# A change to a kernel

A Trainium2 kernel in Tile. Each change is traced through the code before it is run; then its result is given, and at the end why.

## The inputs

From the reference program:

~~~python
D_MODEL = 1024
BATCH = 1
SEQ = 256
DEPTH = 1
CHUNK = 64
MIX_WIDTH = D_MODEL
CONV_WIDTH = MIX_WIDTH // 2
CONV_KSIZE = 31
RW_WIDTH = MIX_WIDTH - CONV_WIDTH
RW_HEAD_DIM = 64
RW_HEADS = RW_WIDTH // RW_HEAD_DIM
LORA_W = 64
LORA_A = 64
LORA_G = 128
RW_PROJ = 3 * RW_WIDTH + LORA_W + LORA_A + LORA_G
IN_PROJ = 2 * CONV_WIDTH + RW_PROJ
PEER_HEADS = 8
PEER_NKEYS = 128
PEER_TOPK = 16
PEER_QDIM = 256
PEER_N_EXPERTS = PEER_NKEYS * PEER_NKEYS
PEER_TOKEN_BLOCK = 128
ALPHA = (2.0 * DEPTH) ** 0.25
BETA = (8.0 * DEPTH) ** -0.25
LN_EPS = 1e-5
GN_EPS = 64e-5
MEM_LEN = 256
HEAD_DIM = 64
EPS = 1e-6
CONV_CH = D_MODEL // 4
MOBA_WIDTH = D_MODEL // 2
N_MOBA_HEADS = MOBA_WIDTH // HEAD_DIM
GLA_WIDTH = D_MODEL // 4
N_GLA_HEADS = 4
GLA_DV = GLA_WIDTH // N_GLA_HEADS
GLA_DK = GLA_DV // 2
GLA_KEY_WIDTH = N_GLA_HEADS * GLA_DK
GLA_GATE_RANK = 16
GLA_GATE_NORMALIZER = 16.0
GLA_CHUNK = 64
MOBA_BLOCK = 256
MOBA_TOPK = 3
MOBA_QCHUNK = 32
CONV_K = 3
N_XATTN_HEADS = 4
def setup_inputs(seed=0):
    out = dict(first_inputs(seed))
    for name, value in second_inputs(seed + 1).items():
        if name != "x":
            out[name + "_2"] = value
    return out
def setup_inputs(seed=0):
    import zlib
    import numpy as np
    out = dict(_drawn_inputs(seed))
    spreads = {}
    factors = {'cond_b': 3.762,
     'conv_b': 6.8,
     'conv_ln_g': 8.0,
     'conv_ln_b': 8.0,
     'rw_w2': 8.0,
     'rw_a0': 8.0,
     'rw_kk': 8.0,
     'rw_ka': 7.241,
     'rw_rk': 3.635,
     'rw_lnx_g': 8.0,
     'rw_lnx_b': 8.0,
     'sc_conv_b_2': 6.086,
     'gla_b_gate_2': 8.0,
     'gla_norm_g_2': 3.992,
     'norm_xattn_g_2': 8.0,
     'norm_mem_g_2': 7.272,
     'ffn_conv_b_2': 23.459,
     'norm_ffn_g_2': 8.0}
    for name, (base, spread) in spreads.items():
        noise = np.random.default_rng([zlib.crc32(name.encode()), seed]).standard_normal(out[name].shape)
        drawn = base * np.exp(spread * noise) if base else spread * noise
        out[name] = __import__('jax').numpy.asarray(drawn.astype(out[name].dtype))
    for name, factor in factors.items():
        out[name] = (out[name] * factor).astype(out[name].dtype)
    return out
~~~

## The kernel

This version passes the check below. Parts that the changes do not touch are left out, as marked.

~~~python
import math
from contextlib import ExitStack
import numpy as np
import concourse.bass as bass
import concourse.tile as tile
from concourse import mybir
from concourse._compat import with_exitstack
F32 = mybir.dt.float32
F32R = mybir.dt.float32r
BF16 = mybir.dt.bfloat16
F16 = mybir.dt.float16
U32 = mybir.dt.uint32
AF = mybir.ActivationFunctionType
OP = mybir.AluOpType
AX = mybir.AxisListType
P = 128
T = 256
D = 1024
KC = 8
ALPHA = 2.0 ** 0.25
LN_EPS = 1e-5
GN_EPS = 64e-5
EPS = 1e-6
RES_EPS = LN_EPS / ALPHA**2
NEXP = 128
NFF = 2752
NZA = 74
NTK = 18
W2_ORDER = (0, 4, 1, 5, 2, 6, 3, 7, 24, 19, 18, 8, 9, 10, 11, 20, 21, 22, 23, 14, 15, 16, 17, 12, 13)
WO2_ORDER = (6, 7, 2, 3, 4, 5, 0, 1)
COLS = [
    ("c", 8), ("cond_b", 48), ("mu_shift", 14), ("conv_w", 124), ("conv_b", 4), ("conv_ln_g", 4),
    ("conv_ln_b", 4), ("rw_a0", 4), ("rw_kk", 4), ("rw_ka", 4), ("rw_rk", 4), ("rw_lnx_g", 4),
    ("rw_lnx_b", 4), ("ln1_g", 8), ("ln1_b", 8), ("ln2_g", 8), ("ln2_b", 8),
    ("norm_mix_g_2", 8), ("norm_xattn_g_2", 8), ("norm_mem_g_2", 8), ("norm_ffn_g_2", 8),
# ... lines 36 to 43 left out
NCOL = _o
C64 = -math.exp(-0.5)
def _consts():
    i = np.arange(P)
    parts = {}
    parts["ident"] = np.eye(P)
    parts["ones"] = np.ones((P, P))
    parts["bones"] = (i[:, None] // 64 == i[None, :] // 64) * 1.0
    mid = (i[:, None] < 64) * 1.0
    inc = (i[:, None] <= i[None, :]) * 1.0
    tri = np.concatenate([-mid, inc - mid, mid], 1)
    parts["tri_w"] = tri * np.float32(C64)
    parts["tri_g"] = tri / 16.0
    parts["msk"] = np.concatenate([i[:, None] < i[None, :], i[:, None] <= i[None, :]], 1) * 1.0
    parts["hblk"] = (i[:, None] // 32 == np.arange(T)[None, :] // 64) * 1.0
    lv = []
    for n in (1, 2, 4, 8, 16, 32, 64):
        a, b = i[:, None], i[None, :]
        lv.append((a // (2 * n) == b // (2 * n)) & (b % (2 * n) >= n) & (a % (2 * n) < n))
    parts["lvl"] = np.concatenate(lv, 1) * 1.0
    parts["eps"] = np.broadcast_to(np.array([LN_EPS, GN_EPS, EPS, RES_EPS])[None, :], (P, 4))
    parts["iota"] = np.broadcast_to(i[None, :], (P, P)) * 1.0
    parts["iota16"] = np.broadcast_to(np.arange(16)[None, :], (P, 16)) * 1.0
    tt = np.concatenate([i, i + P])
    rel = np.arange(T)[None, :] - tt[:, None]
    rel = np.where(rel <= 0, rel, -1.0e9)
    parts["rel"] = np.concatenate([rel[:P, :P], rel[P:]], 1)
    group = {"ident": 0, "ones": 0, "bones": 0, "eps": 0, "tri_w": 1, "msk": 1, "lvl": 1, "iota": 2, "iota16": 2}
    off, arrs = {}, ([], [], [], [])
    for k, v in parts.items():
        w = group.get(k, 3)
        off[k] = (w, sum(a.shape[1] for a in arrs[w]), v.shape[1])
        arrs[w].append(v.astype(np.float32))
    return off, [np.ascontiguousarray(np.concatenate(a, 1)) for a in arrs]
CONST_OFF, CONST = _consts()
def _col(v):
    v = np.asarray(v).reshape(-1)
    return v.reshape(-1, P).T
def _blocks(w):
    k, n = w.shape
    return np.ascontiguousarray(w.reshape(k // P, P, n // P, P).transpose(2, 1, 0, 3).reshape(n // P, P, k))
def _host(i):
    i = {k: np.asarray(v) for k, v in i.items()}
    a = {}
    a["xT"] = np.ascontiguousarray(i["x"][0].T.reshape(KC, P, T).transpose(1, 0, 2))
    a["memT"] = np.ascontiguousarray(i["mem_2"][0].T.reshape(KC, P, T).transpose(1, 0, 2))
    a["c_row"] = np.ascontiguousarray(np.broadcast_to(i["c"], (P, D)))
    fcw, fcb = i["ffn_conv_w_2"][0], i["ffn_conv_b_2"][0]
    order = np.concatenate([np.arange(0, 21 * P), np.arange(NFF, NFF + 21 * P), np.arange(21 * P, NFF), np.arange(NFF + 21 * P, 2 * NFF)])
    src = {
        "conv_w": i["conv_w"].reshape(31, 4, P).transpose(1, 0, 2).reshape(-1),
        "sc_conv_w_2": i["sc_conv_w_2"][0].reshape(3, 2, P).transpose(1, 0, 2).reshape(-1),
        "gla_norm_g_2": np.concatenate([i["gla_norm_g_2"][0], i["gla_norm_g_2"][0]]),
        "ffn_conv_w_2": fcw[:, order].reshape(3, 43, P).transpose(1, 0, 2).reshape(-1),
        "ffn_conv_b_2": fcb[order],
    }
    a["cols"] = np.ascontiguousarray(np.concatenate([_col(src.get(n, i[n])) for n, _ in COLS], 1))
    a["consts0"], a["consts1"], a["consts2"], a["consts3"] = CONST
    pairs = [j for b in range(8) for j in (b, 8 + b)] + list(range(16, 48))
    a["cond"] = i["cond_w"].T.reshape(48, P, D)[pairs].transpose(1, 0, 2)
    w = i["w_in"]
    wr = w[:, 1024:]
    cv = [_blocks(w[:, n * P : (n + 1) * P]) for b in (2, 3, 0) for n in (4 + b, b)]
    head = np.concatenate([wr[:, 1536:], wr[:, 512:1024], w[:, 5 * P : 6 * P], w[:, P : 2 * P]], 1)
    a["w_in"] = np.concatenate([head.reshape(KC, P, D), _blocks(wr[:, :512]), _blocks(wr[:, 1024:1536])] + cv, 0)
    a["w2"] = np.concatenate([i["rw_w2"], i["rw_w0"][None, :]], 0)
    a["a2"] = np.ascontiguousarray(i["rw_a2"])
    a["g2"] = np.ascontiguousarray(i["rw_g2"])
# ... lines 112 to 126 left out
    wd = i["ffn_w_down_2"][0]
    a["w_down"] = np.concatenate([wd, wd[21 * P:]], 0).reshape(22, P, D)
    return {k: np.ascontiguousarray(v) for k, v in a.items()}
def r3(ap, b):
    return ap.rearrange("p (b t) -> p b t", b=b)
@with_exitstack
def body(ctx: ExitStack, tc: tile.TileContext, A: dict, out: bass.AP):
    nc = tc.nc
    pe, act, dve, pool, sp = nc.tensor, nc.scalar, nc.vector, nc.gpsimd, nc.sync
    cp = ctx.enter_context(tc.tile_pool(name="cp", bufs=1))
    wp = ctx.enter_context(tc.tile_pool(name="wp", bufs=1))
    pp = ctx.enter_context(tc.tile_pool(name="pp", bufs=8, space=bass.MemoryType.PSUM))
    def bank(name="bk"):
        return pp.tile([P, 512], F32, tag="bk", name=name)
    cols = cp.tile([P, NCOL], F32, name="cols")
    cst = [cp.tile(CONST[0].shape, F32, name="cst0"), None, cp.tile(CONST[2].shape, F32, name="cst2"), None]
    def col(name, j=0, n=1):
        o = COL0[name] + j
        return cols[:, o : o + n]
    def con(name):
        w, o, n = CONST_OFF[name]
        return cst[w][:, o : o + n]
    xres = cp.tile([P, KC, T], F32, name="xres")
# ... lines 150 to 153 left out
    ident, ones, bones = con("ident"), con("ones"), con("bones")
    mod = cp.tile([P, 48], F32, name="mod")
    omu = cp.tile([P, 14], F32, name="omu")
    def wraw(src):
        t = wp.tile([P, D], F32, tag="wraw", name="wraw", bufs=3)
        sp.dma_start(t, src)
        return t
    def wsplit(raw, sub=None):
        hi = wp.tile([P, D], F32R, tag="whi", name="whi", bufs=3)
        lo = wp.tile([P, D], F32R, tag="wlo", name="wlo", bufs=3)
        act.activation(hi, raw, AF.Copy)
        (sub or dve).tensor_tensor(lo, raw, hi, op=OP.subtract)
        return hi, lo
    def wload(src, sub=None):
        return wsplit(wraw(src), sub)
    def mm3(wh, wl, job):
        for k, (o, ahi, alo, first, last) in enumerate(job):
            w = wh[:, k * P : (k + 1) * P]
            pe.matmul(o, w, ahi, start=first, stop=False)
            pe.matmul(o, w, alo, start=False, stop=False)
        for k, (o, ahi, alo, first, last) in enumerate(job):
            pe.matmul(o, wl[:, k * P : (k + 1) * P], ahi, start=False, stop=last)
# ... lines 176 to 185 left out
    def ahead():
        key = next(seq)
        if key:
            n, j = key
            cur.append((key, wload(A[n][j], pool if j % 2 and (n == "wq" or n == "u" and j < 2 * NTK) else dve)))
    def take(key):
        got, w = cur.pop(0)
        assert got == key, (got, key)
        return w
    def project(n, j, o, ahi, alo):
        mm3(*take((n, j)), [(o, ahi[:, k], alo[:, k], k == 0, k == KC - 1) for k in range(KC)])
        ahead()
    def kjob(acc, ahi, alo, first, last):
        return [(accv(acc, b), ahi, alo, first and b % 2 == 0, last and b % 2 == 1) for b in range(KC)]
    def project_k(n, j, acc, ahi, alo, first, last):
        mm3(*take((n, j)), kjob(acc, ahi, alo, first, last))
        ahead()
    def accv(acc, b):
        return acc[b // 2][:, (b % 2) * T : (b % 2) * T + T]
    def rms_split(x3, gname, hi, lo, sq, b):
        g = col(gname, b)
        act.activation(hi[:, b], x3[:, b], AF.Copy, scale=g)
        dve.scalar_tensor_tensor(lo[:, b], x3[:, b], g, hi[:, b], op0=OP.mult, op1=OP.subtract)
        act.activation(sq[:, b], x3[:, b], AF.Square)
    def rms_scale(sq, rs):
        ps = bank()
        colsum(ps[:, :T], ones, sq, KC)
        rsqrt_(rs, ps[:, :T], 1.0 / D, EPS)
    def evac(dst, ps, rs):
        dve.tensor_tensor(dst, ps, rs, op=OP.mult)
    def hs(h):
        return slice((h % 2) * 64, (h % 2) * 64 + 64)
    def asplit(hi, lo, x):
        act.activation(hi, x, AF.Copy)
        dve.tensor_tensor(lo, x, hi, op=OP.subtract)
    def bc(ap, n):
        return ap[:, None, :].to_broadcast([P, n, ap.shape[-1]])
    EPSC = {LN_EPS: 0, GN_EPS: 1, EPS: 2, RES_EPS: 3}
    def rsqrt_(o, src, scale, eps):
        e = con("eps")[:, EPSC[eps] : EPSC[eps] + 1] if eps else 0.0
        act.activation(o, src, AF.Ln, scale=scale, bias=e)
        act.activation(o, o, AF.Exp, scale=-0.5)
    def colsum(o, lhs, x3, n):
        for b in range(n):
            pe.matmul(o, lhs, x3[:, b], start=b == 0, stop=b == n - 1)
    def layer_norm(pl, x3, xc, sq, n, nm, eps=LN_EPS):
        ps = bank()
        colsum(ps[:, :T], ones, x3, n)
        mean = pl.tile([P, T], F32, tag="ln_mean", name=f"mean_{nm}")
        act.activation(mean, ps[:, :T], AF.Copy, scale=1.0 / (n * P))
        ps2 = bank()
        for b in range(n):
            dve.tensor_tensor(xc[:, b], x3[:, b], mean, op=OP.subtract)
            act.activation(sq[:, b], xc[:, b], AF.Square)
            pe.matmul(ps2[:, :T], ones, sq[:, b], start=b == 0, stop=b == n - 1)
        rstd = pl.tile([P, T], F32, tag="ln_rstd", name=f"rstd_{nm}")
        rsqrt_(rstd, ps2[:, :T], 1.0 / (n * P), eps)
        return rstd
    def modmul(w, b, c_row, junk):
        dve.scalar_tensor_tensor(junk, w, 1.0, c_row, op0=OP.mult, op1=OP.mult, accum_out=mod[:, b : b + 1])
    def modblk(b, c_row, junk):
        modmul(wraw(A["cond"][:, b]), b, c_row, junk)
    def modfin(b0, n, one):
        m = mod[:, b0 : b0 + n]
        if one:
            dve.scalar_tensor_tensor(m, m, 1.0, col("cond_b", b0, n), op0=OP.add, op1=OP.add)
        else:
            dve.tensor_tensor(m, m, col("cond_b", b0, n), op=OP.add)
    dr = ctx.enter_context(tc.tile_pool(name="dr", bufs=1, space=bass.MemoryType.DRAM))
    xk_d = dr.tile([P, 2, T], F32, name="xk_d")
    xv_d = dr.tile([P, 2, T], F32, name="xv_d")
    c0 = ExitStack()
    ph0 = c0.enter_context(tc.tile_pool(name="ph0", bufs=1))
    with ExitStack() as c1:
        pa = c1.enter_context(tc.tile_pool(name="pa", bufs=1))
        def tl(shape, name, tag=None, dt=F32, bufs=1):
            return (ph0 if tag in ("X3", "X4") else pa).tile(shape, dt, tag=tag or name, name=name, bufs=bufs)
        c_row = tl([P, D], "c_row")
        sp.dma_start(c_row, A["c_row"])
        act.activation(c_row, c_row, AF.Silu)
        junk = tl([P, D], "junk", dt=BF16)
        cw4 = tl([P, 4, D], "cw", "AR")
        pair, raws = [], []
        def pair_load():
            k = len(pair)
            src = A["cond"][:, 2 * k : 2 * k + 2]
            if k < 4:
# ... lines 273 to 288 left out
        for _ in range(KC):
# ... lines 290 to 297 left out
        def keep_warm(n):
            ps = bank("warm")
            for _ in range(n):
                pe.matmul(ps, zw[:, 0:P], zw, start=True, stop=True)
# ... lines 302 to 309 left out
        ps = bank()
# ... lines 311 to 314 left out
        ps = bank()
# ... lines 316 to 325 left out
        def mods(b):
            modmul(pair[b][0], b, c_row, junk)
            modmul(pair[b][1], 8 + b, c_row, junk)
            modfin(b, 1, False)
            modfin(8 + b, 1, True)
        mods(0)
        for b in range(KC):
            dve.tensor_tensor(xc[:, b], xc[:, b], rstd, op=OP.mult)
            act.activation(xc[:, b], xc[:, b], AF.Identity, scale=mod[:, 8 + b : 9 + b], bias=mod[:, b : b + 1])
            for k, (o, x, _, first, last) in enumerate(kjob(acc, xc[:, b], None, b == 0, b == KC - 1)):
                pe.matmul(o, raws[b][:, k * P : (k + 1) * P], x, start=first, stop=last)
            if b + 1 < KC:
                mods(b + 1)
            asplit(ahi[:, b], alo[:, b], xc[:, b])
        pool.tensor_scalar(omu, col("mu_shift", 0, 14), -1.0, 1.0, op0=OP.mult, op1=OP.add)
        sp.dma_start(w2, A["w2"])
        sp.dma_start(a2[64:P, :], A["a2"])
        ahead()
        ahead()
        sp.dma_start(cst[1], A["consts1"])
        sp.dma_start(g2, A["g2"])
        sp.dma_start(cst[2], A["consts2"])
        ug = tl([P, 4, 30 + T], "ug")
        yc = tl([P, 4, T], "yc")
        pool.memset(ug[:, :, 0:30], 0.0)
        taps = []
        def proj(blk):
            ps = bank()
            project("w_in", blk, ps[:, :T], ahi, alo)
            return ps[:, :T]
        def conv_in(b, gate, val):
            sgt = tl([P, T], "sgt")
            act.activation(sgt, gate(), AF.Sigmoid)
            dve.tensor_tensor(ug[:, b, 30:], val(), sgt, op=OP.mult)
            taps.extend((b, j) for j in range(31))
        def conv(n, on_dve=False):
            for _ in range(min(n, len(taps))):
                b, j = taps.pop(0)
                w, u = col("conv_w", b * 31 + j), ug[:, b, j : j + T]
                if j == 0:
                    act.activation(yc[:, b], u, AF.Identity, scale=w, bias=col("conv_b", b))
                elif on_dve:
                    dve.scalar_tensor_tensor(yc[:, b], u, w, yc[:, b], op0=OP.mult, op1=OP.add)
                else:
                    tp = tl([P, T], "tp", bufs=2)
                    act.activation(tp, u, AF.Copy, scale=w)
                    pool.tensor_tensor(yc[:, b], yc[:, b], tp, op=OP.add)
        def shifted(ps, mu_j, dst):
            act.activation(dst, ps, AF.Copy, scale=omu[:, mu_j : mu_j + 1])
            dve.scalar_tensor_tensor(dst[:, 1:], ps[:, : T - 1], col("mu_shift", mu_j), dst[:, 1:], op0=OP.mult, op1=OP.add)
        X1 = tl([P, 2, 4, T], "X1")
        X2 = tl([P, 2, 4, T], "X2")
        X3 = tl([P, 2, 4, T], "X3", "X3")
# ... lines 379 to 387 left out
        vT = tl([P, 4, T], "vT")
# ... lines 389 to 393 left out
        AR = tl([P, 2, 4, 2, 2, P], "AR")
        for pr in range(2):
            pool.memset(AR[64 - pr * 64 : P - pr * 64, pr], 0.0)
        def c2(t3):
            return t3.rearrange("p h (c t) -> p h c t", c=2)
        def bsum(x3):
            o = [bank(), bank()]
            for j in range(2):
                pe.matmul(o[j], bones, x3[:, 2 * j : 2 * j + 2], start=True, stop=True)
            return o
        R0, V0 = 8, 12
# ... lines 405 to 415 left out
            ps = bank()
            pe.matmul(ps, th[:, tb * P : (tb + 1) * P], w2, start=True, stop=True)
            act.activation(sg[:, tb], ps, AF.Sigmoid)
        conv(2)
        shifted(proj(R0 + 1), 1, rT[:, 1])
        for hp in range(4):
            ps = bank()
            pe.matmul(ps[:, :T], a2[:, hp * P : (hp + 1) * P], wdad, start=True, stop=True)
            act.activation(aT[:, hp], ps[:, :T], AF.Sigmoid, bias=col("rw_a0", hp))
        conv(2)
        shifted(proj(R0 + 2), 2, rT[:, 2])
        for hp in range(4):
            act.activation(t1[:, hp], kT[:, hp], AF.Square, scale=col("rw_kk", hp))
        conv(2)
        ss = bsum(t1)
        for j in range(2):
            dve.tensor_scalar(t1[:, 2 * j : 2 * j + 2], r3(ss[j], 2), 1e-24, None, op0=OP.max)
        act.activation(t1, t1, AF.Ln)
        act.activation(t1, t1, AF.Exp, scale=-0.5)
        shifted(proj(R0 + 3), 3, rT[:, 3])
        def decays(hp):
            ps = bank()
            for tb in range(2):
                pe.matmul(ps[:, tb * 130 : tb * 130 + 130], sg[:, tb, hp * P : (hp + 1) * P], con("tri_w"), start=True, stop=True)
            pv = ps[:, 0:260].rearrange("p (t n) -> p t n", t=2)
            act.activation(Pf[:, hp], pv, AF.Exp)
            act.activation(iP[:, hp].rearrange("p (t n) -> p t n", t=2), pv[:, :, 1:129], AF.Exp, scale=-1.0)
        decays(0)
        conv(2)
        shifted(proj(V0), 8, vT[:, 0])
        decays(1)
        decays(2)
        conv(2)
        for hp in range(4):
            dve.scalar_tensor_tensor(kk[:, hp], kT[:, hp], col("rw_kk", hp), t1[:, hp], op0=OP.mult, op1=OP.mult)
        shifted(proj(V0 + 1), 9, vT[:, 1])
        decays(3)
        dve.tensor_tensor(bT, kk, aT, op=OP.mult)
        conv(3)
        dve.tensor_tensor(bT, bT, iP, op=OP.mult)
        conv(3)
        conv_in(2, lambda: proj(16), lambda: proj(17))
        for pr in range(2):
            dve.scalar_tensor_tensor(AR[hs(pr), pr, :, :, 0], c2(kk)[hs(pr)], -1.0, Ppr[hs(pr)], op0=OP.mult, op1=OP.mult)
        conv(6)
        shifted(proj(V0 + 2), 10, vT[:, 2])
        dve.tensor_tensor(AR[hs(0), 0, :, :, 1], c2(rT)[hs(0)], Pin[hs(0)], op=OP.mult)
        conv(3)
        shifted(proj(V0 + 3), 11, vT[:, 3])
        dve.tensor_tensor(AR[hs(1), 1, :, :, 1], c2(rT)[hs(1)], Pin[hs(1)], op=OP.mult)
        conv(3)
        oka = tl([P, 4], "oka")
        pool.tensor_scalar(oka, col("rw_ka", 0, 4), -1.0, 1.0, op0=OP.mult, op1=OP.add)
        for hp in range(4):
            dve.tensor_scalar(t2[:, hp], aT[:, hp], col("rw_ka", hp), oka[:, hp : hp + 1], op0=OP.mult, op1=OP.add)
        dve.tensor_tensor(kT, kT, t2, op=OP.mult)
        conv_in(3, lambda: proj(18), lambda: proj(19))
        dve.tensor_tensor(ktT, kT, iP, op=OP.mult)
        conv(6)
        for hp in range(4):
            dve.scalar_tensor_tensor(kT[:, hp], rT[:, hp], col("rw_rk", hp), kT[:, hp], op0=OP.mult, op1=OP.mult)
        conv_in(0, lambda: proj(20), lambda: proj(21))
        conv(6)
        for hp in range(4):
            ps = bank()
            pe.matmul(ps[:, :T], g2[:, hp * P : (hp + 1) * P], gd, start=True, stop=True)
# ... lines 482 to 484 left out
        for j in range(2):
            dve.tensor_tensor(bon[:, 2 * j : 2 * j + 2], r3(bns[j], 2), vT[:, 2 * j : 2 * j + 2], op=OP.mult)
        AB = tl([P, 16, 2, P], "ABt", "AB")
        AK = tl([P, 16, 2, P], "AKt", "AK")
        mskb = con("msk")[:, None, :].to_broadcast([P, 2, 256])
        def amat(src, dst, u0):
            ps = bank()
            for uu in range(2):
                u = u0 + uu
                tb, h = u // 8, u % 8
                pe.matmul(ps[:, uu * T : (uu + 1) * T], src[:, h // 2, tb * P : (tb + 1) * P], AR[:, h % 2, h // 2, tb].rearrange("p a t -> p (a t)"), start=True, stop=True)
            dve.tensor_tensor(dst[:, u0 : u0 + 2].rearrange("p u a t -> p u (a t)"), r3(ps, 2), mskb, op=OP.mult)
        TT = tl([P, 16, P], "TT", "X1")
        TN = tl([P, 16, P], "TN", "X2")
        W = tl([P, 16, P], "W", "X3")
        idb = ident[:, None, :].to_broadcast([P, 4, P])
        offs = {}
        def gsl(g):
            return slice(g * 4, g * 4 + 4)
        def lv_off(li, g):
            off = tl([P, 4, P], "off", bufs=4)
            lv = con("lvl")[:, li * P : li * P + P]
            pool.tensor_tensor(off, AB[:, gsl(g), 0, :], lv[:, None, :].to_broadcast([P, 4, P]), op=OP.mult)
            offs[li, g] = off
        def lv0(g):
            off = offs[0, g]
            dve.tensor_tensor(TT[:, gsl(g)], off, idb, op=OP.add)
            ps = bank()
            for uu in range(4):
                pe.matmul(ps[:, uu * P : (uu + 1) * P], off[:, uu], ident, start=True, stop=True)
            dve.tensor_tensor(TN[:, gsl(g)], r3(ps, 4), idb, op=OP.add)
        def lvW(li, g):
            off = offs.pop((li, g))
            ps = bank()
            for uu in range(4):
                pe.matmul(ps[:, uu * P : (uu + 1) * P], off[:, uu], TN[:, g * 4 + uu], start=True, stop=True)
            act.activation(W[:, gsl(g)], r3(ps, 4), AF.Copy)
            if li < 6:
                lv_off(li + 1, g)
        def lvD(li, g):
            if li < 6:
                ps2 = bank()
                for uu in range(4):
                    pe.matmul(ps2[:, uu * P : (uu + 1) * P], TT[:, g * 4 + uu], W[:, g * 4 + uu], start=True, stop=True)
                dve.tensor_tensor(TN[:, gsl(g)], TN[:, gsl(g)], r3(ps2, 4), op=OP.add)
            ps1 = bank()
            for uu in range(4):
                pe.matmul(ps1[:, uu * P : (uu + 1) * P], W[:, g * 4 + uu], TT[:, g * 4 + uu], start=True, stop=True)
            dve.tensor_tensor(TT[:, gsl(g)], TT[:, gsl(g)], r3(ps1, 4), op=OP.add)
        vN = tl([P, 2, 512], "vN")
        bN = tl([P, 512], "bN")
        kN = tl([P, 512], "kN")
        RH0 = tl([P, 8, 64], "RH0")
        RH1 = tl([P, 8, 2, 64], "RH1")
        def to_tok(srcs, dst):
            ps = bank()
            for hp in range(4):
                pe.transpose(ps[:, hp * P : (hp + 1) * P], srcs(hp), ident)
            act.activation(dst, ps, AF.Copy)
        def akv(g):
            ps = bank()
            tb = g // 2
            for uu in range(4):
                u = g * 4 + uu
                hp = (u % 8) // 2
                pe.matmul(ps[:, uu * P : (uu + 1) * P], AK[:, u, 0], vN[:, tb, hp * P : (hp + 1) * P], start=True, stop=True)
            h0 = (g % 2) * 4
            for pr in range(2):
# ... lines 553 to 558 left out
        def side():
            for u0 in range(0, 16, 2):
                amat(ktT, AK, u0)
                yield
            for tb in range(2):
                to_tok(lambda hp: vT[:, hp, tb * P : (tb + 1) * P], vN[:, tb])
                yield
            to_tok(lambda hp: bT[:, hp, 0:P], bN)
            yield
            to_tok(lambda hp: ktT[:, hp, 0:P], kN)
            yield
            for pr in range(2):
                ps = bank()
                for hp in range(4):
                    pe.transpose(ps[:, hp * P : (hp + 1) * P], AR[:, pr, hp, 1, 0], ident)
                act.activation(RH1.rearrange("p (h r) x n -> p r h x n", r=2)[:, pr, :, 0], ps.rearrange("p (h r n) -> p r h n", h=4, r=2)[:, pr], AF.Copy)
                yield
            for g in range(4):
                akv(g)
                yield
        for u0 in range(0, 16, 4):
            amat(bT, AB, u0)
            amat(bT, AB, u0 + 2)
            lv_off(0, u0 // 4)
        sd = side()
        for g in range(4):
            next(sd)
            lv0(g)
            lv_off(1, g)
            conv(2)
            conv(2, True)
        mrest = iter(range(16, 40))
        todo = [(li, g) for li in range(1, 7) for g in range(4)]
        lvW(*todo[0])
        for k, (li, g) in enumerate(todo):
            if k + 1 < len(todo):
                lvW(*todo[k + 1])
            lvD(li, g)
            next(sd, None)
            conv(2)
            conv(3, True)
            if k % 2:
                modblk(next(mrest), c_row, junk)
            if k == 16:
                conv(len(taps))
                xcc, sqc = tl([P, 4, T], "xcc", "vT"), tl([P, 4, T], "sqc", "ug")
                rstdc = layer_norm(pa, yc, xcc, sqc, 4, "conv")
                ychi, yclo = tl([P, 4, T], "ychi", "yc", F32R), tl([P, 4, T], "yclo", "ug", F32R)
                for b in range(4):
                    dve.tensor_tensor(xcc[:, b], xcc[:, b], rstdc, op=OP.mult)
                    act.activation(xcc[:, b], xcc[:, b], AF.Silu, scale=col("conv_ln_g", b), bias=col("conv_ln_b", b))
                    asplit(ychi[:, b], yclo[:, b], xcc[:, b])
        for b in mrest:
            modblk(b, c_row, junk)
        modfin(16, 8, False)
        dve.tensor_scalar(mod[:, 16:24], mod[:, 16:24], 1.0 / ALPHA, None, op0=OP.mult)
        modfin(24, 8, False)
        modfin(32, 8, True)
        HG = tl([P, 16, 2, 64], "HG", "X4")
# ... lines 618 to 636 left out
        ps = bank()
# ... lines 638 to 644 left out
        QT = tl([P, 4, P], "QT", "RH1")
        ps = bank()
# ... lines 647 to 660 left out
        ps = bank()
# ... lines 662 to 698 left out
        def memkv(b):
            ps = bank()
            project("xwkv", b, ps[:, :T], m_s[:, 0], m_s[:, 1])
            evac(xk[:, b] if b < 2 else xv[:, b - 2], ps[:, :T], mrs)
# ... lines 703 to 732 left out
    with ExitStack() as c2:
        ph = c2.enter_context(tc.tile_pool(name="ph", bufs=1))
        hkT = ph.tile([P, 3, T], F32, name="hkT")
        ZGa = ph.tile([P, NZA, T], F32, name="ZGa")
        zgb = []
        ck = ExitStack()
        pk = ck.enter_context(tc.tile_pool(name="pk", bufs=1))
        vals = pk.tile([P, 2, 2, 8, 16], F32, name="vals")
        idxs = pk.tile([P, 2, 2, 8, 16], U32, name="idxs")
        io16 = pk.tile([P, 16], BF16, name="io16")
        act.activation(io16, con("iota16"), AF.Copy)
        def top16(x, scr, v, i):
            dve.max(v[:, 0:8], x)
            dve.match_replace(scr, v[:, 0:8], x, -3.0e38)
            dve.max_index(i[:, 0:8], v[:, 0:8], x)
            dve.max(v[:, 8:16], scr)
            dve.max_index(i[:, 8:16], v[:, 8:16], scr)
        stage = {}
        def query(h):
            q = pk.tile([P, 2, T], F32, tag="q", name="q", bufs=2)
# ... lines 753 to 756 left out
            ky = pk.tile([P, 2, P], F32, tag="ky", name="ky", bufs=2)
# ... lines 758 to 762 left out
            s_ = pk.tile([P, 2, 2, P], F32, tag="s_", name="s_", bufs=3)
            act.activation(s_.rearrange("p a b n -> p (a b n)"), ps, AF.Copy)
            stage[h] = s_
        def topk_steps():
            for h in range(8):
                for tb in range(2):
                    for half in range(2):
                        scr = pk.tile([P, P], F32, tag="scr", name="scr", bufs=2)
                        top16(stage[h][:, tb, half], scr, vals[:, tb, half, h], idxs[:, tb, half, h])
                        yield
            for tb in range(2):
                cand = pk.tile([P, 8, 16, 16], F32, tag="k8a", name="cand")
                v1, v2 = vals[:, tb, 0], vals[:, tb, 1]
                sh = [P, 8, 16, 16]
                sc = pk.tile([P, 8, 16], F32, tag="sc", name="sc")
                ci = pk.tile([P, 8, 16], U32, tag="ci", name="ci")
                for h in range(8):
                    pool.tensor_tensor(cand[:, h], v1[:, h, :, None].to_broadcast(sh[:1] + sh[2:]), v2[:, h, None, :].to_broadcast(sh[:1] + sh[2:]), op=OP.add)
                    scr2 = pk.tile([P, T], F32, tag="scr2", name="scr2", bufs=2)
                    top16(cand[:, h].rearrange("p a b -> p (a b)"), scr2, sc[:, h], ci[:, h])
                    yield
                ex = pk.tile([P, 8, 16], F32, tag="ex", name="ex")
                sm = pk.tile([P, 8, 1], F32, tag="sm", name="sm")
# ... lines 786 to 792 left out
                for half in range(2):
                    ab = pk.tile([P, 8, 16], U32, tag="ab", name="ab", bufs=2)
# ... lines 795 to 798 left out
                    abf = pk.tile([P, 8, 16], BF16, tag="abf", name="abf", bufs=2)
                    dve.tensor_copy(abf, ab)
                    ib = pk.tile([P, 8, 16], BF16, tag="ib", name="ib", bufs=2)
                    dve.tensor_copy(ib, idxs[:, tb, half])
                    eq = pk.tile([P, 8, 16, 16], BF16, tag="eq", name="eq")
# ... lines 804 to 807 left out
                    sel = pk.tile([P, 8, 16], F32, tag="sel", name="sel", bufs=2)
# ... lines 809 to 822 left out
        def gate_octet(to, nj):
            sh = [P, 4, P, 2]
            tsl = slice(to * 8, to * 8 + 8)
            def tok2(ap):
                return ap[:, tsl].rearrange("p (q r) -> p q r", r=2)[:, :, None, :].to_broadcast(sh)
            ga, gb, gh = (pg.tile(sh, F16, tag="g1h", name=n, bufs=5) for n in ("ga", "gb", "gh"))
# ... lines 829 to 849 left out
        def u_pair(jp, nt):
            ps = bank()
            for jj in range(2):
                project("u", 2 * jp + jj, ps[:, jj * T : (jj + 1) * T], hhi, hlo)
            j = 2 * jp
            dst = ZGa[:, j : j + 2] if j < NZA else zgb[0][:, j - NZA : j - NZA + 2]
            z = r3(ps, 2)
            if nt < T:
                act.activation(dst[:, :, nt:], z[:, :, nt:], AF.Gelu)
            if nt:
                act.activation(z[:, :, :nt], z[:, :, :nt], AF.Gelu)
                dve.tensor_tensor(dst[:, :, :nt], dst[:, :, :nt], z[:, :, :nt], op=OP.mult)
# ... lines 862 to 865 left out
        for _ in steps:
            pass
        ck.close()
        pz = c2.enter_context(tc.tile_pool(name="pz", bufs=1))
        ZGb = pz.tile([P, NEXP - NZA, T], F32, name="ZGb")
        zgb.append(ZGb)
        cg = ExitStack()
        pg = cg.enter_context(tc.tile_pool(name="pg", bufs=1))
        ghl = pg.tile([P, 2, T], F16, name="ghl")
        act.activation(ghl[:, 0], hkT[:, 0], AF.Copy, scale=2.0**15)
        dve.scalar_tensor_tensor(ghl[:, 1], hkT[:, 0], 2.0**15, ghl[:, 0], op0=OP.mult, op1=OP.subtract)
        i16 = pg.tile([P, 2, T], F16, name="i16")
        act.activation(i16, hkT[:, 1:3], AF.Copy)
        io2 = pg.tile([P, P, 2], F16, name="io2")
# ... lines 880 to 888 left out
        pv = c2.enter_context(tc.tile_pool(name="pv", bufs=1))
        c_row, junk = pv.tile([P, D], F32, name="c_row2"), pv.tile([P, D], BF16, name="junk2")
        act.dma_start(c_row, A["c_row"])
        y2 = [[bank() for _ in range(2)] for _ in range(2)]
        def down_v(j, zh, zl):
            wh, wl = take(("v", j))
            first, last = j == 0, j == NEXP - 1
            for k, (z, w) in enumerate(((zh, wh), (zl, wh), (zh, wl))):
                for tb in range(2):
                    for half in range(2):
                        pe.matmul(y2[tb][half], z[:, tb * P : (tb + 1) * P], w[:, half * 512 : half * 512 + 512], start=first and k == 0, stop=last and k == 2)
            ahead()
        for g in range(NEXP // 4):
            tg = ("X3", "X4")[g % 2]
            zs = ph0.tile([P, 2, 4, T], F32R, tag=tg, name="zs")
# ... lines 904 to 916 left out
        y2s = ph0.tile([P, 2, 2, 512], F32, tag="X3", name="y2s")
# ... lines 918 to 930 left out
    with ExitStack() as c3:
        pb = c3.enter_context(tc.tile_pool(name="pb", bufs=1))
        cst[3] = pb.tile(CONST[3].shape, F32, name="cst3")
        act.dma_start(cst[3], A["consts3"])
        xc = pb.tile([P, KC, T], F32, tag="b8a", name="xc_ln2")
        sq = pb.tile([P, KC, T], F32, tag="b8b", name="sq_ln2")
        rstd = layer_norm(pb, xres, xc, sq, KC, "ln2", RES_EPS)
        hi = pb.tile([P, KC, T], F32R, tag="hi", name="hi")
        lo = pb.tile([P, KC, T], F32R, tag="lo", name="lo")
        sq2 = pb.tile([P, KC, T], F32, tag="b8b", name="sq_mix")
# ... lines 941 to 950 left out
        rs = pb.tile([P, T], F32, tag="rs", name="rs", bufs=2)
        rms_scale(sq2, rs)
        rs8 = pb.tile([P, T], F32, tag="rs8", name="rs8")
        dve.tensor_scalar(rs8, rs, 0.125, None, op0=OP.mult)
        def pblk(j):
            ps = bank()
            project("w_in_2", j, ps[:, :T], hi, lo)
            return ps[:, :T]
        def t3(n, name, w=T, dt=F32, tag=None, bufs=1):
            return pb.tile([P, n, w], dt, tag=tag or name, name=name, bufs=bufs)
        mq = pb.tile([P, 2, 4, T], F32, name="mq")
        xq = pb.tile([P, 2, 2, T], F32, name="xq")
# ... lines 963 to 965 left out
        kdm = pb.tile([P, 4, T], F32, name="kdm")
# ... lines 967 to 972 left out
        gg = pb.tile([17, P], F32, name="gg")
        act.dma_start(gg, A["gg"])
        lra = pb.tile([17, T], F32, name="lra")
# ... lines 976 to 980 left out
        def tok(src, n, dst):
            ps = bank()
            for b in range(n):
                pe.transpose(ps[:, b * P : (b + 1) * P], src(b), ident)
            act.activation(dst, ps[:, : n * P], AF.Copy)
        mvN = t3(2, "mvN", 512)
        S = t3(8, "S", 384)
        rel = con("rel")
        mx, sm = t3(8, "mx", 2), t3(8, "sm", 2)
        HALF = ((0, slice(0, P)), (1, slice(P, 384)))
        def mo_qk(i):
            ps = pblk(i) if i else pq[0]
            for pr in range(2):
                dve.tensor_tensor(mq[hs(pr), pr, i], ps[hs(pr)], rs8[hs(pr)], op=OP.mult)
            evac(mk[:, i], pblk(4 + i) if i else pq[1], rs)
# ... lines 996 to 1008 left out
        def mo_pv(hp):
            po = bank()
            pTs = []
            for h in (2 * hp, 2 * hp + 1):
# ... lines 1013 to 1015 left out
                pT = pb.tile([P, 384], F32, tag="pT", name="pT", bufs=2)
# ... lines 1017 to 1026 left out
        kdN = pb.tile([P, P], F32, name="kdN")
        gvN = t3(2, "gvN")
        AT = pb.tile([P, 2, 4, P], F32, name="AT")
        Sg = pb.tile([P, T], F32, name="Sg")
        gsc = pb.tile([P, 1], F32, name="gsc")
        oT, osq = t3(2, "oT"), t3(2, "osq")
        def gla_decay():
            dve.tensor_copy(lra[0:16, :], lr[0:16, 0])
            ps = bank()
            for tb in range(2):
                pe.matmul(ps[:, tb * P : (tb + 1) * P], lra[:, tb * P : (tb + 1) * P], gg, start=True, stop=True)
            z = r3(ps[:, :T], 2)
            dve.tensor_scalar(la, z, 0.0, None, op0=OP.min)
            dve.scalar_tensor_tensor(e1, la, 2.0, z, op0=OP.mult, op1=OP.subtract)
            act.activation(e1, e1, AF.Exp)
            act.activation(e1, e1, AF.Ln, bias=1.0)
            dve.tensor_tensor(la, la, e1, op=OP.subtract)
# ... lines 1044 to 1056 left out
        def gla_att():
            tok(lambda b: kd[:, 0], 1, kdN)
            for tb in range(2):
                tok(lambda b: gv_[:, b, tb * P : (tb + 1) * P], 2, gvN[:, tb])
                ps = bank()
                for h in range(4):
                    pe.matmul(ps[:, h * P : (h + 1) * P], kdm[:, h, tb * P : (tb + 1) * P], qd[:, tb], start=True, stop=True)
                dve.tensor_copy(AT[:, tb], r3(ps, 4))
                pool.affine_select(AT[:, tb], AT[:, tb], pattern=[[0, 4], [1, P]], compare_op=OP.is_ge, fill=0.0, base=0, channel_multiplier=-1)
            ps = bank()
            pe.matmul(ps[:, :T], kdN, gvN[:, 0], start=True, stop=True)
            dve.scalar_tensor_tensor(Sg, ps[:, :T], gsc, con("hblk"), op0=OP.mult, op1=OP.mult)
        def gla_out():
            po = bank()
            for h in range(4):
                for tb in range(2):
                    o0 = (h // 2) * T + tb * P
                    pe.matmul(po[hs(h), o0 : o0 + P], gvN[:, tb, h * 64 : h * 64 + 64], AT[:, tb, h], start=True, stop=True)
            act.activation(oT, r3(po, 2), AF.Copy)
            po = bank()
            for hp in range(2):
                pe.matmul(po[:, hp * P : (hp + 1) * P], Sg[:, hp * P : (hp + 1) * P], qd[:, 1], start=True, stop=True)
            dve.tensor_tensor(oT[:, :, P:], oT[:, :, P:], r3(po[:, :T], 2), op=OP.add)
            act.activation(osq, oT, AF.Square)
        def gla_norm():
            ps = bank()
            pe.matmul(ps, bones, osq, start=True, stop=True)
            rsqrt_(osq, r3(ps, 2), 1.0 / 64, EPS)
            dve.scalar_tensor_tensor(oT, oT, col("gla_norm_g_2"), osq, op0=OP.mult, op1=OP.mult)
            dve.tensor_tensor(oT, oT, go, op=OP.mult)
            asplit(yhi[:, 6:8], ylo[:, 6:8], oT)
        def sconv():
            dve.tensor_tensor(chh[:, :, 2:], chh[:, :, 2:], cc, op=OP.mult)
            for b in range(2):
                act.activation(cc[:, b], chh[:, b, 0:T], AF.Identity, scale=col("sc_conv_w_2", b * 3), bias=col("sc_conv_b_2", b))
                for j in (1, 2):
                    dve.scalar_tensor_tensor(cc[:, b], chh[:, b, j : j + T], col("sc_conv_w_2", b * 3 + j), cc[:, b], op0=OP.mult, op1=OP.add)
                dve.tensor_tensor(cc[:, b], cc[:, b], cb[:, b], op=OP.mult)
                asplit(yhi[:, b], ylo[:, b], cc[:, b])
# ... lines 1096 to 1133 left out
        hi = pb.tile([P, KC, T], F32R, tag="hi", name="hi")
        lo = pb.tile([P, KC, T], F32R, tag="lo", name="lo")
        sq = pb.tile([P, KC, T], F32, tag="b8b", name="sq_xa")
        rs = pb.tile([P, T], F32, tag="rs", name="rs", bufs=2)
# ... lines 1138 to 1144 left out
        rs8 = pb.tile([P, T], F32, tag="rs8", name="rs8")
        dve.tensor_scalar(rs8, rs, 0.125, None, op0=OP.mult)
        xo_hi, xo_lo = t3(2, "xo_hi", dt=F32R), t3(2, "xo_lo", dt=F32R)
        XS = t3(8, "XS", 384, tag="S").rearrange("p (h t) n -> p h t n", t=2)[:, :, :, 0:T]
        mx2, sm2 = t3(4, "mx2", 2), t3(4, "sm2", 2)
        def xa_s(h):
            for tb in range(2):
                ps = bank()
                pe.matmul(ps[:, :T], xq[:, h % 2, h // 2, tb * P : (tb + 1) * P], xk[:, h // 2], start=True, stop=True)
                dve.tensor_reduce(mx2[:, h, tb : tb + 1], ps[:, :T], axis=AX.X, op=OP.max, negate=True)
                act.activation(XS[:, h, tb], ps[:, :T], AF.Exp, bias=mx2[:, h, tb : tb + 1], accum_out=sm2[:, h, tb : tb + 1])
            dve.reciprocal(sm2[:, h], sm2[:, h])
            for tb in range(2):
                dve.tensor_scalar(XS[:, h, tb], XS[:, h, tb], sm2[:, h, tb : tb + 1], None, op0=OP.mult)
        def xa_pv(hp):
            po = bank()
            xps = []
            for h in (2 * hp, 2 * hp + 1):
                xpT = pb.tile([P, 2, T], F32, tag="xpT", name="xpT", bufs=2)
# ... lines 1164 to 1183 left out
        hi = pb.tile([P, KC, T], F32R, tag="hi", name="hi")
        lo = pb.tile([P, KC, T], F32R, tag="lo", name="lo")
        sq = pb.tile([P, KC, T], F32, tag="b8b", name="sq_ffn")
        rs = pb.tile([P, T], F32, tag="rs", name="rs", bufs=2)
# ... lines 1188 to 1191 left out
        def up(blk):
            ps = bank()[:, :T]
            project("w_up", blk, ps, hi, lo)
            return ps
        def conv_blk(blk, ps):
            u_ = pb.tile([P, T], F32, tag="fu", name="fu", bufs=4)
            evac(u_, ps, rs)
            y_ = pb.tile([P, T], F32, tag="fy", name="fy", bufs=4)
            w0, w1, w2_ = (col("ffn_conv_w_2", blk * 3 + j) for j in range(3))
            act.activation(y_, u_, AF.Identity, scale=w2_, bias=col("ffn_conv_b_2", blk))
            dve.scalar_tensor_tensor(y_[:, 1:], u_[:, : T - 1], w1, y_[:, 1:], op0=OP.mult, op1=OP.add)
            dve.scalar_tensor_tensor(y_[:, 2:], u_[:, : T - 2], w0, y_[:, 2:], op0=OP.mult, op1=OP.add)
            return y_
        def down(k, fh, fl):
            project_k("w_down", k, acc, fh, fl, k == 0, k == 21)
        pend = []
        for k in range(22):
            fh = pb.tile([P, T], F32R, tag="fh", name="fh", bufs=4)
            fl = pb.tile([P, T], F32R, tag="fl", name="fl", bufs=4)
# ... lines 1211 to 1217 left out
            else:
                y_ = conv_blk(42, up(42))
                ya = pb.tile([P, T], F32, tag="fy", name="fy", bufs=4)
                yg = pb.tile([P, T], F32, tag="fy", name="fy", bufs=4)
# ... lines 1222 to 1235 left out
        sq = pb.tile([P, KC, T], F32, tag="b8b", name="sq_fin")
        ps = bank()
# ... lines 1238 to 1240 left out
        rs = pb.tile([P, T], F32, tag="rs", name="rs_fin", bufs=2)
        rsqrt_(rs, ps[:, :T], 1.0 / D, EPS)
        o8 = pb.tile([P, KC, T], F32, tag="b8a", name="o8")
# ... lines 1244 to 1252 left out
def kernel(**inputs):
# ... lines 1254 to 1257 left out
    for name, a in _host(inputs).items():
        arrays[f"in_{name}_dram"] = a
        A[name] = nc.dram_tensor(f"in_{name}_dram", a.shape, mybir.dt.from_np(a.dtype), kind="ExternalInput").ap()
    o = nc.dram_tensor("out_0_dram", (P, KC, T), F32, kind="ExternalOutput").ap()
# ... lines 1262 to 1267 left out
~~~

## The check

Each version is built for the chip and then run in the instruction-level simulator with its race detector on. The run must end, and the outputs must be finite and agree with the reference within bounds. A version can fail by a data race, a semaphore race, a deadlock, NaN or inf, wrong values, a read of memory that it has not written, or a refusal by the build. The simulator fills memory that was never written with NaN and refuses most reads of bytes that still belong to an earlier tile. Tile gives a tile its slot at its first write; tiles of one tag take their slots in the order in which the code first writes them, while other ready work may be reordered; a deadlock over slots is found when the kernel is built.

## Change 1, to the kernel above

~~~diff
--- before.py
+++ after.py
@@ -26,10 +26,11 @@
 NFF = 2752
 NZA = 74
 NTK = 18
+UW = 30 + 256 + 1
 W2_ORDER = (0, 4, 1, 5, 2, 6, 3, 7, 24, 19, 18, 8, 9, 10, 11, 20, 21, 22, 23, 14, 15, 16, 17, 12, 13)
 WO2_ORDER = (6, 7, 2, 3, 4, 5, 0, 1)
 COLS = [
-    ("c", 8), ("cond_b", 48), ("mu_shift", 14), ("conv_w", 124), ("conv_b", 4), ("conv_ln_g", 4),
+    ("c", 8), ("cond_b", 48), ("mu_shift", 14), ("conv_w", 128), ("conv_b", 4), ("conv_ln_g", 4),
     ("conv_ln_b", 4), ("rw_a0", 4), ("rw_kk", 4), ("rw_ka", 4), ("rw_rk", 4), ("rw_lnx_g", 4),
     ("rw_lnx_b", 4), ("ln1_g", 8), ("ln1_b", 8), ("ln2_g", 8), ("ln2_b", 8),
     ("norm_mix_g_2", 8), ("norm_xattn_g_2", 8), ("norm_mem_g_2", 8), ("norm_ffn_g_2", 8),
@@ -61,6 +62,7 @@
         a, b = i[:, None], i[None, :]
         lv.append((a // (2 * n) == b // (2 * n)) & (b % (2 * n) >= n) & (a % (2 * n) < n))
     parts["lvl"] = np.concatenate(lv, 1) * 1.0
+    parts["m32"] = (i[:, None] % 32 == np.arange(32)[None, :]) * 1.0
     parts["eps"] = np.broadcast_to(np.array([LN_EPS, GN_EPS, EPS, RES_EPS])[None, :], (P, 4))
     parts["iota"] = np.broadcast_to(i[None, :], (P, P)) * 1.0
     parts["iota16"] = np.broadcast_to(np.arange(16)[None, :], (P, 16)) * 1.0
@@ -68,7 +70,7 @@
     rel = np.arange(T)[None, :] - tt[:, None]
     rel = np.where(rel <= 0, rel, -1.0e9)
     parts["rel"] = np.concatenate([rel[:P, :P], rel[P:]], 1)
-    group = {"ident": 0, "ones": 0, "bones": 0, "eps": 0, "tri_w": 1, "msk": 1, "lvl": 1, "iota": 2, "iota16": 2}
+    group = {"ident": 0, "ones": 0, "bones": 0, "eps": 0, "tri_w": 1, "msk": 1, "lvl": 1, "m32": 1, "iota": 2, "iota16": 2}
     off, arrs = {}, ([], [], [], [])
     for k, v in parts.items():
         w = group.get(k, 3)
@@ -91,7 +93,7 @@
     fcw, fcb = i["ffn_conv_w_2"][0], i["ffn_conv_b_2"][0]
     order = np.concatenate([np.arange(0, 21 * P), np.arange(NFF, NFF + 21 * P), np.arange(21 * P, NFF), np.arange(NFF + 21 * P, 2 * NFF)])
     src = {
-        "conv_w": i["conv_w"].reshape(31, 4, P).transpose(1, 0, 2).reshape(-1),
+        "conv_w": np.concatenate([i["conv_w"], np.zeros((1, 512), np.float32)], 0).reshape(8, 4, 4, 4, 32).transpose(2, 3, 0, 1, 4).reshape(-1),
         "sc_conv_w_2": i["sc_conv_w_2"][0].reshape(3, 2, P).transpose(1, 0, 2).reshape(-1),
         "gla_norm_g_2": np.concatenate([i["gla_norm_g_2"][0], i["gla_norm_g_2"][0]]),
         "ffn_conv_w_2": fcw[:, order].reshape(3, 43, P).transpose(1, 0, 2).reshape(-1),
@@ -252,6 +254,7 @@
         else:
             dve.tensor_tensor(m, m, col("cond_b", b0, n), op=OP.add)
     dr = ctx.enter_context(tc.tile_pool(name="dr", bufs=1, space=bass.MemoryType.DRAM))
+    ug_d = [dr.tile([P, UW], F32, name=f"ug_d{b}") for b in range(4)]
     xk_d = dr.tile([P, 2, T], F32, name="xk_d")
     xv_d = dr.tile([P, 2, T], F32, name="xv_d")
     c0 = ExitStack()
@@ -345,10 +348,10 @@
         sp.dma_start(cst[1], A["consts1"])
         sp.dma_start(g2, A["g2"])
         sp.dma_start(cst[2], A["consts2"])
-        ug = tl([P, 4, 30 + T], "ug")
+        ug = tl([P, 4, UW], "ug")
         yc = tl([P, 4, T], "yc")
         pool.memset(ug[:, :, 0:30], 0.0)
-        taps = []
+        pool.memset(ug[:, :, UW - 1 :], 0.0)
         def proj(blk):
             ps = bank()
             project("w_in", blk, ps[:, :T], ahi, alo)
@@ -356,20 +359,25 @@
         def conv_in(b, gate, val):
             sgt = tl([P, T], "sgt")
             act.activation(sgt, gate(), AF.Sigmoid)
-            dve.tensor_tensor(ug[:, b, 30:], val(), sgt, op=OP.mult)
-            taps.extend((b, j) for j in range(31))
-        def conv(n, on_dve=False):
-            for _ in range(min(n, len(taps))):
-                b, j = taps.pop(0)
-                w, u = col("conv_w", b * 31 + j), ug[:, b, j : j + T]
-                if j == 0:
-                    act.activation(yc[:, b], u, AF.Identity, scale=w, bias=col("conv_b", b))
-                elif on_dve:
-                    dve.scalar_tensor_tensor(yc[:, b], u, w, yc[:, b], op0=OP.mult, op1=OP.add)
-                else:
-                    tp = tl([P, T], "tp", bufs=2)
-                    act.activation(tp, u, AF.Copy, scale=w)
-                    pool.tensor_tensor(yc[:, b], yc[:, b], tp, op=OP.add)
+            dve.tensor_tensor(ug[:, b, 30 : 30 + T], val(), sgt, op=OP.mult)
+            sp.dma_start(ug_d[b], ug[:, b])
+            i = len(stack)
+            us = cv[:, (i % 2) * UC : (i % 2 + 1) * UC].rearrange("p (q t) -> p q t", q=4)
+            for k in range(4):
+                sp.dma_start(us[32 * k : 32 * k + 32], ug_d[b].rearrange("(q c) x -> c q x", q=4)[:, :, k : k + 28 + T])
+            stack[b] = (us, cv[:, 2 * UC : 2 * UC + 1024].rearrange("p (j c) -> p j c", c=32) if i % 2 else tl([P, 32, 32], "wd", "RH1"))
+        UC = 4 * (28 + T)
+        cv = tl([P, 4096], "cv", "AK")
+        stack = {}
+        def conv(b):
+            us, wd = stack[b]
+            wc = col("conv_w", b * 32, 32)
+            pool.tensor_tensor(wd, con("m32")[:, None, :].to_broadcast([P, 32, 32]), wc[:, :, None].to_broadcast([P, 32, 32]), op=OP.mult)
+            ps = bank()
+            for j in range(8):
+                for q in range(4):
+                    pe.matmul(ps[32 * q : 32 * q + 32, 0:T], wd[:, q * 8 + j], us[:, q, 4 * j : 4 * j + T], start=j == 0, stop=j == 7)
+            act.activation(yc[:, b], ps[:, 0:T], AF.Identity, bias=col("conv_b", b))
         def shifted(ps, mu_j, dst):
             act.activation(dst, ps, AF.Copy, scale=omu[:, mu_j : mu_j + 1])
             dve.scalar_tensor_tensor(dst[:, 1:], ps[:, : T - 1], col("mu_shift", mu_j), dst[:, 1:], op0=OP.mult, op1=OP.add)
@@ -416,17 +424,14 @@
             ps = bank()
             pe.matmul(ps, th[:, tb * P : (tb + 1) * P], w2, start=True, stop=True)
             act.activation(sg[:, tb], ps, AF.Sigmoid)
-        conv(2)
         shifted(proj(R0 + 1), 1, rT[:, 1])
         for hp in range(4):
             ps = bank()
             pe.matmul(ps[:, :T], a2[:, hp * P : (hp + 1) * P], wdad, start=True, stop=True)
             act.activation(aT[:, hp], ps[:, :T], AF.Sigmoid, bias=col("rw_a0", hp))
-        conv(2)
         shifted(proj(R0 + 2), 2, rT[:, 2])
         for hp in range(4):
             act.activation(t1[:, hp], kT[:, hp], AF.Square, scale=col("rw_kk", hp))
-        conv(2)
         ss = bsum(t1)
         for j in range(2):
             dve.tensor_scalar(t1[:, 2 * j : 2 * j + 2], r3(ss[j], 2), 1e-24, None, op0=OP.max)
@@ -441,29 +446,23 @@
             act.activation(Pf[:, hp], pv, AF.Exp)
             act.activation(iP[:, hp].rearrange("p (t n) -> p t n", t=2), pv[:, :, 1:129], AF.Exp, scale=-1.0)
         decays(0)
-        conv(2)
         shifted(proj(V0), 8, vT[:, 0])
         decays(1)
         decays(2)
-        conv(2)
         for hp in range(4):
             dve.scalar_tensor_tensor(kk[:, hp], kT[:, hp], col("rw_kk", hp), t1[:, hp], op0=OP.mult, op1=OP.mult)
         shifted(proj(V0 + 1), 9, vT[:, 1])
         decays(3)
         dve.tensor_tensor(bT, kk, aT, op=OP.mult)
-        conv(3)
         dve.tensor_tensor(bT, bT, iP, op=OP.mult)
-        conv(3)
         conv_in(2, lambda: proj(16), lambda: proj(17))
+        conv(1)
         for pr in range(2):
             dve.scalar_tensor_tensor(AR[hs(pr), pr, :, :, 0], c2(kk)[hs(pr)], -1.0, Ppr[hs(pr)], op0=OP.mult, op1=OP.mult)
-        conv(6)
         shifted(proj(V0 + 2), 10, vT[:, 2])
         dve.tensor_tensor(AR[hs(0), 0, :, :, 1], c2(rT)[hs(0)], Pin[hs(0)], op=OP.mult)
-        conv(3)
         shifted(proj(V0 + 3), 11, vT[:, 3])
         dve.tensor_tensor(AR[hs(1), 1, :, :, 1], c2(rT)[hs(1)], Pin[hs(1)], op=OP.mult)
-        conv(3)
         oka = tl([P, 4], "oka")
         pool.tensor_scalar(oka, col("rw_ka", 0, 4), -1.0, 1.0, op0=OP.mult, op1=OP.add)
         for hp in range(4):
@@ -471,11 +470,10 @@
         dve.tensor_tensor(kT, kT, t2, op=OP.mult)
         conv_in(3, lambda: proj(18), lambda: proj(19))
         dve.tensor_tensor(ktT, kT, iP, op=OP.mult)
-        conv(6)
         for hp in range(4):
             dve.scalar_tensor_tensor(kT[:, hp], rT[:, hp], col("rw_rk", hp), kT[:, hp], op0=OP.mult, op1=OP.mult)
+        conv(2)
         conv_in(0, lambda: proj(20), lambda: proj(21))
-        conv(6)
         for hp in range(4):
             ps = bank()
             pe.matmul(ps[:, :T], g2[:, hp * P : (hp + 1) * P], gd, start=True, stop=True)
@@ -485,7 +483,6 @@
         for j in range(2):
             dve.tensor_tensor(bon[:, 2 * j : 2 * j + 2], r3(bns[j], 2), vT[:, 2 * j : 2 * j + 2], op=OP.mult)
         AB = tl([P, 16, 2, P], "ABt", "AB")
-        AK = tl([P, 16, 2, P], "AKt", "AK")
         mskb = con("msk")[:, None, :].to_broadcast([P, 2, 256])
         def amat(src, dst, u0):
             ps = bank()
@@ -535,7 +532,6 @@
         bN = tl([P, 512], "bN")
         kN = tl([P, 512], "kN")
         RH0 = tl([P, 8, 64], "RH0")
-        RH1 = tl([P, 8, 2, 64], "RH1")
         def to_tok(srcs, dst):
             ps = bank()
             for hp in range(4):
@@ -582,11 +578,12 @@
             lv_off(0, u0 // 4)
         sd = side()
         for g in range(4):
-            next(sd)
             lv0(g)
             lv_off(1, g)
-            conv(2)
-            conv(2, True)
+            if g % 2 == 0:
+                conv(3 - g * 3 // 2)
+        AK = tl([P, 16, 2, P], "AKt", "AK")
+        RH1 = tl([P, 8, 2, 64], "RH1")
         mrest = iter(range(16, 40))
         todo = [(li, g) for li in range(1, 7) for g in range(4)]
         lvW(*todo[0])
@@ -595,12 +592,9 @@
                 lvW(*todo[k + 1])
             lvD(li, g)
             next(sd, None)
-            conv(2)
-            conv(3, True)
             if k % 2:
                 modblk(next(mrest), c_row, junk)
-            if k == 16:
-                conv(len(taps))
+            if k == 10:
                 xcc, sqc = tl([P, 4, T], "xcc", "vT"), tl([P, 4, T], "sqc", "ug")
                 rstdc = layer_norm(pa, yc, xcc, sqc, 4, "conv")
                 ychi, yclo = tl([P, 4, T], "ychi", "yc", F32R), tl([P, 4, T], "yclo", "ug", F32R)
~~~

### Trace

1. Inventory of the hunks.
 - `UW = 287`. `conv_w` columns go 124 → 128, which moves every later column offset.
 - New constant `m32` [128,32] joins group 1.
 - The host layout of `conv_w` is rebuilt with a zero 32nd tap.
 - Four DRAM tiles `ug_d0..3` [128,287] are added.
 - `ug` widens to 287 and gets a second memset at column 286.
 - `conv_in` adds one store and four loads on `sp`. Tile `cv` (tag "AK") holds two `us` slots and a `wd` area; another `wd` uses tag "RH1".
 - `conv(b)` becomes a Pool product, 32 matmuls into one bank, and one activation. Tag `tp` disappears.
 - The old tap calls are dropped. `conv(1)`, `conv(2)`, `conv(3)`, `conv(0)` are placed by hand.
 - `AK` and `RH1` are created later, `next(sd)` leaves the g loop, and the conv layer norm moves from k == 16 to k == 10.

2. Host layout. `conv_w` padded to (32,512) is reshaped (8,4,4,4,32) = (j,k,b,q,c), with tap 4j+k and channel 128b+32q+c. The transpose (2,3,0,1,4) gives (b,q,j,k,c). `_col` cuts runs of 128, so column = 32b+8q+j and partition = 32k+c. There are 32·512/128 = 128 columns, matching COLS. The concatenate needs a 2-D `i["conv_w"]`. The drawn shape is not printed.

3. Does the device arithmetic use the same indices? `wd[p,a,m] = m32[p,m]·wc[p,a]`, nonzero where p%32 = m. The load puts `ug_d[32q+c, k+t]` at `us[32k+c, q, t]`. The matmul with `wd[:, q*8+j]` and `us[:, q, 4*j:4*j+T]` gives, at output row 32q+m, the sum over k of w[4j+k, 128b+32q+m]·ug[32q+m, 4j+k+t].
 - First case, j=0,k=0: tap 0 at ug[t], as the old code had.
 - Middle case, j=3,k=2: tap 14 at ug[14+t].
 - Last case, j=7,k=3: tap 31, weight zero, at ug[31+t].
 The bias comes in the activation. The values match the old sum.

4. Could the zero tap multiply NaN? Its highest read is 31+255 = 286, written by `pool.memset(ug[:, :, UW - 1 :], 0.0)`. Columns 0..29 have their memset and 30..285 the DVE product, so the store of `ug[:, b]` covers 287 written columns.

5. Bounds. The load with k=3 spans 3..287, exactly UW. `us` holds 284 columns, and 4·7+256 = 284. UC = 4·284 = 1136, so the slots cover 0..1135 and 1136..2271, and `wd` covers 2272..3295, inside 4096. The RH1 `wd` has 1024 floats, equal to RH1's 8·2·64. `cv` has 4096 floats, equal to AK's 16·2·128. The shapes [32,4,284] agree on both DMA sides, and the SBUF side steps partitions only in dim 0.

6. PSUM flags: j is outer and q inner, so four groups are open in one bank. Does one group's `start` wipe another? The Trainium skill's PSUM page says the trn2 clear covers the bank times the 32-partition quadrants written, and that groups in different quadrants of one bank are independent. Group q writes rows 32q..32q+31, exactly one quadrant. Column tiles may share a bank; all matmuls use the full 128 rows, so no two row tiles meet. Output starts 0/32/64/96 are the positions the TensorE page allows. The activation reads after j=7 of every q, tracked through the tile.

7. Call order. `conv_in(1)` is not among the printed calls, and lines 405 to 415 are left out. The head weights hold blocks 6 and 7 for b=1, ahead of R0=8, and the old code popped taps right after those lines, which supports its being there. Then i is 0 for b=1, 1 for b=2, 2 for b=3, 3 for b=0.
 - `conv_in(2)` fills slot 1; `conv(1)` reads slot 0 with the RH1 `wd`.
 - `conv_in(3)` refills slot 0 after `conv(1)`; `conv(2)` reads slot 1 and the `wd` in `cv`.
 - `conv_in(0)` refills slot 1 after `conv(2)`.
 - In the loop, g=0 gives `conv(3)`; g=2 gives 3 − 6//2 = 0, `conv(0)`.
 Each of the four blocks is computed once, and each refill follows the read of its predecessor in the traced order. Tile turns that into waits.

8. Is DRAM store-then-load ordered? The DMA page says the same queue does not order two DMAs; a completion wait must. `ug_d[b]` is a tile from the DRAM pool, so its read after write is a tracked dependency and receives the semaphore. Each b has its own name. The two differently named `cst` tiles, both live in a `bufs=1` pool in SBUF, show that names separate slots there when no `tag=` is given.

9. Slot cycles. Tag RH1: `wd` for b=1 is written in `conv(1)`, `wd` for b=3 in `conv(3)`, then RH1 in `side`, then QT. Every predecessor's last reader precedes its successor's first write. Tag AK: `cv` is last read in `conv(0)` at g=2; AK is first written at k=0 through `amat(ktT, AK, u0)`. The generator body starts only at the first `next(sd, None)`, after both assignments, so the closure names exist. A left-out tile on tag "AK" or "RH1" cannot be judged.

10. SP queue: could a store or load block weights that it itself needs? In the printed calls (b=2, 3 and 0) the store waits for the product of `proj` blocks whose weights were queued earlier by `ahead()`. The slot 0 refill waits for `conv(1)`, whose inputs are queued earlier: its four loads, `cst[1]` and `cols`. No wait points forward.

11. `side` has 8+2+1+1+2+4 = 18 yields, and the todo loop has 24 trips. AK is done by k=7, vT is transposed at k=8 and 9, bN at 10, kN at 11, RH1 at 12 and 13, and akv at 14..17. At k == 10 `xcc` takes tag "vT": the last printed vT reader was at k=9. `sqc` takes "ug" after all four stores. `yc` is complete since g=2. `akv` is partly left out; its printed part reads AK and vN, both ready by then.

12. Operands and space. The Pool product reads SBUF only and writes SBUF; `con("m32")` lies in `cst[1]`, loaded from `consts1` before. All matmul operands are fp32. `tp` returns 2 KiB, while `m32` adds 128 bytes, `ug` 16 and `cols` 16. The growth of `cols` persists into later phases, whose totals cannot be formed. The removed `conv` calls took no needed wait with them, since `yc` has only its new activations as writers.

13. Weighing. No printed line gives a fault. The riskiest new access is the interleaved four-quadrant accumulation, closed by output slice `ps[32 * q : 32 * q + 32, 0:T]` matching the zero region. Next is the reuse of tag AK by `cv`, closed by AK's first write after `conv(0)`. What remains is unseen sharers of these tags and the unseen `conv_w` shape. The forecast is a pass.

Verdict before the run: it passes the check (chance of passing: 80 in 100).

### Result

The version passed the check. It also gave the right result on a Trainium2 chip.

## Why change 1 passed

A near version deadlocked:

~~~text
DeadlockException: Deadlock detected!
Tile memT_2252 (needed by I-2253, InstDMACopy from kernel.py::683) is waiting for a slot of tag 'X3' of pool 'ph0' (bufs=1); all of that tag's slots are held by W_1049.
Tile off_1436 (needed by I-1437, InstTensorTensor from kernel.py::504) is waiting for a slot of tag 'off' (without tag= or offset=, a tile's tag is its name) of pool 'pa' (bufs=4); all of that tag's slots are held by off_1291, off_1318, off_1342, off_1369.
Tile xcc_1387 (needed by I-1397, InstTensorTensor from kernel.py::240) is waiting for a slot of tag 'vT' of pool 'pa' (bufs=1); all of that tag's slots are held by vT_378.
[cut]
~~~

From that version to this one:

~~~diff
--- before.py
+++ after.py
@@ -595,5 +595,5 @@
             if k % 2:
                 modblk(next(mrest), c_row, junk)
-            if k == 6:
+            if k == 10:
                 xcc, sqc = tl([P, 4, T], "xcc", "vT"), tl([P, 4, T], "sqc", "ug")
                 rstdc = layer_norm(pa, yc, xcc, sqc, 4, "conv")
~~~

The narrow place is the conv layer norm that moved from `k == 16` to `k == 10`. Its tile `xcc` takes tag "vT", and the last printed readers of `vT` are the transposes in `to_tok(lambda hp: vT[:, hp, tb * P : (tb + 1) * P], vN[:, tb])`.

`side()` is now first advanced in the todo loop, once per trip, before the `if k == ...` test. Its eight `amat(ktT, AK, u0)` steps use k=0..7, and the two `vT` transposes come at k=8 and k=9. At `if k == 10:` both are already written.

At `k == 6` only seven steps have run, all of them `amat`. `xcc` is then first written ahead of two readers of the tile it must replace. The message names that pair: `xcc_1387` waits for a slot of tag 'vT' held by `vT_378`. Likely the norm's matmul on `sq` and its bank stand before the transposes on TensorE and in tag "bk", so the transposes never come and `vT_378` is never released. The waits on `off_1436` and `memT_2252` are likely consequences.

The rule comes from the stated slot order and the message: a successor in a `bufs=1` tag must not be written ahead of a reader of the predecessor that itself stands behind work waiting for that write, as the transposes likely do here through tag "bk". The kernel before the change had `k == 16` and an earlier start of `side()`, which protected it.

The trace in hindsight. The forecast was right. Step 11 decided it: 18 yields, `vT` transposed at k=8 and k=9, and `xcc` at k == 10, one trip after the last reader. Step 13 did not list this among the riskiest places, though the near version failed exactly there.



Step 2 rested on the unprinted shape of `conv_w`, step 7 on an unprinted `conv_in(1)`, step 9 on unseen sharers of "AK" and "RH1", and step 11 partly on `akv`. The pass settles these doubts for the simulator, and the chip run gave the right result too. Space in later phases, left unsummed in step 12, also sufficed.

To carry over. When a generator of side work starts later and a block that reuses a `bufs=1` tag moves earlier, count the generator's steps by hand and check that the old tile's last reader is written before the new tile's first write.
